# A change to a kernel

A Trainium2 kernel in raw Bass. Each change is traced through the code before it is run; then its result is given, and at the end why.

## The inputs

From the reference program:

~~~python
D_MODEL = 1024
BATCH = 1
SEQ = 256
DEPTH = 1
CHUNK = 64
Q_BLOCK = 128
SB_HEADS = 8
SB_HEAD_DIM = 64
SB_WIDTH = SB_HEADS * SB_HEAD_DIM
RW_HEADS = 8
RW_HEAD_DIM = 64
RW_WIDTH = RW_HEADS * RW_HEAD_DIM
W_LORA = 64
A_LORA = 64
G_LORA = 128
GN_EPS = RW_HEAD_DIM * 1e-5
N_BRANCH = 2
SB_COLS = 3 * SB_WIDTH
RW_COLS = 3 * RW_WIDTH + W_LORA + A_LORA + G_LORA
GATE_COLS = N_BRANCH * D_MODEL
IN_COLS = SB_COLS + RW_COLS + GATE_COLS
D_FF = ((8 * D_MODEL + 3 * 256 - 1) // (3 * 256)) * 256
RMS_EPS = 1e-6
D_MIX = D_MODEL
POOL_WIDTH = D_MIX // 4
POOL_WINDOWS = (2, 4, 8, 16)
N_POOL_GROUPS = len(POOL_WINDOWS)
POOL_GROUP_DIM = POOL_WIDTH // N_POOL_GROUPS
SSD_WIDTH = D_MIX - POOL_WIDTH
SSD_HEAD_DIM = 64
SSD_HEADS = SSD_WIDTH // SSD_HEAD_DIM
SSD_GROUPS = 4
SSD_HEADS_PER_GROUP = SSD_HEADS // SSD_GROUPS
SSD_STATE = 128
SSD_CONV = 4
SSD_CHUNK = 128
SSD_CONV_DIM = SSD_WIDTH + 2 * SSD_GROUPS * SSD_STATE
N_EXPERT_GROUPS = 4
EXPERTS_PER_GROUP = 8
TOP_K = 2
def setup_inputs(seed=0):
    out = dict(first_inputs(seed))
    for name, value in second_inputs(seed + 1).items():
        if name != "x":
            out[name + "_2"] = value
    return out
def setup_inputs(seed=0):
    import zlib
    import numpy as np
    out = dict(_drawn_inputs(seed))
    spreads = {}
    factors = {'lnx_b': 3.911, 'conv_b_2': 3.17, 'b_group_2': 8.0, 'b_router_2': 4.998, 'd_skip_2': 3.068}
    for name, (base, spread) in spreads.items():
        noise = np.random.default_rng([zlib.crc32(name.encode()), seed]).standard_normal(out[name].shape)
        drawn = base * np.exp(spread * noise) if base else spread * noise
        out[name] = __import__('jax').numpy.asarray(drawn.astype(out[name].dtype))
    for name, factor in factors.items():
        out[name] = (out[name] * factor).astype(out[name].dtype)
    return out
~~~

## The kernel

This version passes the check below. Parts that the changes do not touch are left out, as marked.

~~~python
import numpy as np
import concourse.bass as bass
from concourse import mybir
from contextlib import ExitStack
F32 = mybir.dt.float32
F32R = mybir.dt.float32r
U8 = mybir.dt.uint8
I32 = mybir.dt.int32
ALU = mybir.AluOpType
ACT = mybir.ActivationFunctionType
AX = mybir.AxisListType
P = 128
SEQ = 256
NT = SEQ // P
D = 1024
KD = D // P
# ... lines 17 to 41 left out
EF = 512
KE = EF // P
BIG = 1e30
SLOT = 4096
CAP = 64
# ... lines 47 to 59 left out
CONST, NCONST = const_layout()
# ... lines 61 to 63 left out
    same = (i // CH) == (j // CH)
# ... lines 65 to 112 left out
PAR = [
# ... lines 114 to 120 left out
    for rows in PAR:
# ... lines 122 to 129 left out
def plan_banks():
    o = [("par", 0)] + [("hT", 0, kk) for kk in range(4)]
    for mm in RW_ORDER:
# ... lines 133 to 139 left out
    for mm in range(2):
# ... lines 141 to 143 left out
    both = [(i, q) for i in range(NT) for q in range(2)]
# ... lines 145 to 182 left out
ADA_LATE = (6, 7, 8, 9)
# ... lines 184 to 186 left out
NORM1, RW, PROJ, PREP, TOKENS, WKV, GATES, MERGE, POST1, FFN, DOWN, PROJ2, CONV, SCAN, MIXED, MOE = range(16)
BUFFERS = [
# ... lines 189 to 211 left out
    ("mgh", KD * SEQ, MERGE, POST1), ("sil", 2 * SEQ, FFN, FFN), ("dno", NT * D, DOWN, DOWN),
    ("xn2", NT * D, DOWN, PROJ2),
    ("u", NT * POOL, PROJ2, SCAN), ("sz", NT * SSD, PROJ2, MIXED), ("xraw", MX * SEQ, PROJ2, CONV),
    ("xs", MX * SEQ, PROJ2, SCAN), ("band", GRP * (SEQ + P), PROJ2, CONV), ("wp", P, PROJ2, SCAN),
    ("dif", 2 * SEQ, CONV, SCAN), ("dt", 32, CONV, SCAN), ("dtmp", 32, CONV, SCAN), ("da", 32, CONV, SCAN),
    ("acs", 48, CONV, SCAN), ("ea", 32, CONV, SCAN),
# ... lines 218 to 228 stand in the diff
PLACED = {
    "xn0": 0, "kr": 0, "hrw2": 0, "hi0": 0, "mixT": 0, "sa": 0, "ac": 1024, "first_junk": 2048, "qk": 2048,
    "gm": 2048, "xde": 2048, "ew13_1": 2048, "dec": 2816, "az": 4096, "hrw1": 4096, "hi1": 4096, "xtok": 5888,
    "psi": 6144, "ew13_0": 6144, "rz": 7168, "yo": 7424, "dd": 7680, "fT": 8192, "hrw0": 8192, "hh3": 8192,
    "mgh": 8192, "xs": 8192, "xx": 8704, "phi": 9728, "v": 10240, "gates1": 10240, "ew2_3": 10240, "up": 10752,
    "npost": 11264, "xraw": 11776, "xc": 11776, "rT": 12288, "ktok": 12288, "gates2": 12288, "ew2_1": 12288,
    "vT": 13312, "ddT": 13312, "mo": 13312, "hl3": 13312, "orwh": 13312, "cbm": 13312, "fh": 13824, "zb": 14336,
    "hl0": 14336, "st": 14336, "ew2_2": 14336, "btk": 15104, "osbh": 15360, "band": 15360, "wua": 16384, "b": 16384,
    "y": 16384, "ys": 16384, "rt": 16384, "lora": 16896, "hh2": 16896, "onew": 16896, "gT": 17408, "posq": 17408,
    "oneT": 17472, "gate": 17728, "lg": 17792, "dif": 17920, "xn3": 17920, "gup": 18432, "kh": 18432,
# ... lines 239 to 246 stand in the diff
def place(limit):
    at = {name: (PLACED[name], PLACED[name] + w) for name, w, _, _ in BUFFERS}
    for a, _, first, last in BUFFERS:
        for b, _, f, l in BUFFERS:
# ... lines 251 to 255 left out
def build(nc, A, out):
    BANK = plan_banks()
    ctx = ExitStack()
    with ctx:
        sems = {}
        def S(name):
            if name not in sems:
                sems[name] = ctx.enter_context(nc.semaphore(name))
            return sems[name]
        start = {}
        def sb(name, shape, dt=F32):
            start[name] = -(-nc.sbuf_base // 32) * 32
            return ctx.enter_context(nc.sbuf_tensor(name, shape, dt))
        def rounded(name, shape, buffer, words=0):
            return nc.alloc_sbuf_tensor_at(name, [P] + shape, F32R, offset=start[buffer] + 4 * words)
        con = sb("con", [P, NCONST])
# ... lines 272 to 277 left out
        ring = sb("ring", [P, RING, SLOT])
        words = nc.sbuf_bytes_remaining // 4 - 16
        arena = sb("arena", [P, words])
        where = place(words)
        bank = [ctx.enter_context(nc.psum_tensor(f"bank{b}", [P, 512], F32)) for b in range(8)]
# ... lines 283 to 302 left out
        def B(name, *dims):
            a, b = where[name]
            ap = arena[:, a:b]
            if len(dims) == 1:
                return ap.rearrange("p (a b) -> p a b", a=dims[0])
            if len(dims) == 2:
                return ap.rearrange("p (a b c) -> p a b c", a=dims[0], b=dims[1])
            if len(dims) == 3:
# ... lines 311 to 317 stand in the diff
            ("rT", 4), ("lora", 2), ("a", 4), ("lw", 4), ("kk", 4), ("cum", 4), ("qk", 8), ("v", NT)))
        nmr = B("nmr")
        kr = B("kr", PAIRS, NT, 2)
        az, rz = B("az", HEADS), B("rz", HEADS)
        vp, zb = B("vp", NT, HEADS), B("zb", NT, HEADS)
        btok, ktok = B("btok", NT), B("ktok", NT)
        modp = {c: (junk[:, 512 * (c % 2):512 * (c % 2) + 512] if c in ADA_LATE else B("modp", 2)[:, c % 2])
                for c in ADA_EARLY + ADA_LATE}
        gm, dd, ddT, xx, up, tk = (B(n, NT, HEADS) for n in ("gm", "dd", "ddT", "xx", "up", "tk"))
# ... lines 327 to 336 left out
        hT_lo, ring_lo = rounded("h_low", [KD, SEQ], "hT"), rounded("ring_low", [RING, SLOT], "ring")
        merged_hi = rounded("merged_high", [KD, SEQ], "arena", where["mgh"][0])
        merged_lo = [rounded(f"merged_low{n}", [4, SEQ], "arena", where[f"gates{n}"][0]) for n in range(2)]
        u, sz, xraw, xs, band = B("u", NT), B("sz", NT), B("xraw", MX), B("xs", MX), B("band", GRP)
        wp, dif = B("wp", 2), B("dif", 2)
        dtr, dtmp, da = (B(n, NT)[:, :, 0:SH] for n in ("dt", "dtmp", "da"))
# ... lines 343 to 351 stand in the diff
        one, oneT = rounded("one_r", [NT, 2 * P], "arena", where["one"][0]), rounded("one_turned", [SEQ], "arena", where["oneT"][0])
        x_hi, x_lo = (rounded(n, [NT, D], "arena", where[b][0]) for n, b in (("x_high", "xh"), ("x_low", "xn3")))
        y_hi = [rounded(f"y_high{n}", [512], "arena", where[b][0] + EF)[:, :] for n, b in enumerate(("sa", "ac"))]
        a = CONST["gram_mask"][0]
        y_out = con[:, a:a + D].rearrange("p (n c) -> p n c", n=2)
        y_lo = rounded("y_low", [2, 512], "con", a)
# ... lines 358 to 383 left out
        for c, last in enumerate((("qk", 1), ("qk", 3), ("v", 1))):
# ... lines 385 to 395 left out
        stream("sb_out", [(0, cols(A["w_sb_out"][0], 0, D))], ("sem", "sb_used", 1))
# ... lines 397 to 425 left out
        for n, (key, parts, last) in enumerate(W):
# ... lines 427 to 458 left out
            else:
                filled(eng, last)
        WHOLE_NORM = {0: 1, 1: 2, 2: 3, 6: 4}
# ... lines 462 to 467 stand in the diff
                for two in ([base[:, n * SLOT:(n + 1) * SLOT] for n in range(2)], [B(f"ew13_{n}") for n in range(2)])]
# ... lines 469 to 474 stand in the diff
        out_tok = out[0].rearrange("(i p) d -> p i d", p=P)
        block = ctx.enter_context(nc.Block())
        @block.sync
        def _(sp):
            sp.dma_start(xres[:, :, :], x_tok).then_inc(S("x_in"), 16)
            def parameters(t):
                a = 0
                for name, r in PAR[t]:
                    src = A[name].rearrange("x y z -> (x y z)") if len(A[name].shape) == 3 else \
                        A[name].rearrange("x y -> (x y)")
                    sp.dma_start(parrow[a:a + r, t, :], src.rearrange("(r c) -> r c", c=P)).then_inc(S(f"par_in{t}"), 16)
                    a += r
            parameters(0)
            sp.dma_start(con[:, 0:P], A["consts"][:, 0:P]).then_inc(S("ident_in"), 16)
            freed_by = {}
            def bcast(dst, src, n):
                return sp.dma_start(dst, src.partition_broadcast(P)).then_inc(S(n), 16)
            for n, (key, parts, last) in enumerate(W):
                r = n % RING
                if n == 2:
                    sp.dma_start(con[:, P:NCONST], A["consts"][:, P:NCONST]).then_inc(S("con_in"), 16)
                    for t in range(1, NPAR):
                        parameters(t)
                if n == 3:
                    sp.dma_start(wua[0:64, :], A["w_up"][0]).then_inc(S("small_in"), 16)
                    sp.dma_start(wua[64:128, :], A["a_up"][0]).then_inc(S("small_in"), 16)
                    sp.dma_start(gup[:, :], A["g_up"][0]).then_inc(S("small_in"), 16)
                    sp.dma_start(B("lvlf"), A["levels"]).then_inc(S("lvl_in"), 16)
                if key == ("ada", 3):
                    bcast(dtb, A["dt_bias_2"][0], "router_in")
                    sp.dma_start(wgr[:, :, 0:EG], A["w_group_2"][0].rearrange("(p k) c -> p k c", p=P)).then_inc(S("router_in"), 16)
                    sp.dma_start(wgr[:, :, EG:36], A["w_router_2"][0].rearrange("(p k) c -> p k c", p=P)).then_inc(S("router_in"), 16)
# ... lines 507 to 512 left out
                for c0, src in parts:
                    k, w = src.shape[1], src.shape[2]
                    dst = ring[:, r, c0:c0 + k * w].rearrange("p (k c) -> p k c", k=k)
                    if key in PACED:
                        for q in range(4):
                            if q:
                                filled(sp, PACED[key][q - 1])
                            sp.dma_start(dst[:, 2 * q:2 * q + 2, :], src[:, 2 * q:2 * q + 2, :]).then_inc(slot_full[r], 16)
                    else:
                        sp.dma_start(dst, src).then_inc(slot_full[r], 16)
                if key == ("ada", 0):
                    sp.wait_ge(S("bk_bar"), 1)
                    bcast(g1, A["b_ada_2"][0, 2 * D:3 * D], "gate_in")
                    bcast(g2, A["b_ada_2"][0, 5 * D:6 * D], "gate_in")
# ... lines 527 to 537 stand in the diff
                             w2_d[:, bass.ds(e, 1), 2 * c:2 * c + 2, :].rearrange("p e k c -> p (e k) c")
                             ).then_inc(w2_full[q][c], 16)
            sp.wait_ge(S("gms"), NT)
            drained(sp, ("pm",))
            for x in (1, 0):
                if x == 0:
                    for c in range(KE // 2):
                        for y in range(2):
                            load_w2(1, 1, c, y)
# ... lines 547 to 574 stand in the diff
                        sp.wait_ge(S("y_out"), 2 * i + n + 1)
                        sp.dma_start(out_tok[:, i, n * 512:(n + 1) * 512], xres[:, i, n * 512:(n + 1) * 512]).then_inc(S("stored"), 16)
            sp.wait_ge(S("stored"), 16 * 2 * NT)
        @block.tensor
        def _(pe):
# ... lines 580 to 646 left out
            def to_columns(t):
                rows = sum(r for _, r in PAR[t])
                pe.wait_ge(S(f"par_in{t}"), 16 * len(PAR[t]))
                ps = write(pe, ("par", t))
                nc.tensor.transpose(ps[:, 0:rows], parrow[0:rows, t, :], ident[0:rows, 0:rows]).then_inc(*full(("par", t)))
            def lora_out():
# ... lines 653 to 655 left out
                for j in range(2):
                    two = [write(pe, (key, j)) for key in ("lw", "la")]
                    for h in range(2):
                        for n in range(2):
# ... lines 660 to 662 left out
                            if h:
                                last.then_inc(*full((("lw", "la")[n], j)))
                pe.wait_ge(S("lora"), 2)
                for j in range(2):
# ... lines 667 to 670 left out
                    last.then_inc(*full(("lg", j)))
# ... lines 672 to 794 left out
            for j in range(2):
                gate_ps = write(pe, ("ga", j))
                for h in range(4 * j, 4 * j + 4, 2):
# ... lines 798 to 805 left out
                    two = [write(pe, ("l", h + e)) for e in range(2)]
# ... lines 807 to 829 left out
            both = [(i, q) for i in range(NT) for q in range(2)]
# ... lines 831 to 1168 left out
            for i in range(NT):
                pe.wait_ge(S("ys"), i + 1)
# ... lines 1171 to 1206 left out
            last.then_inc(*full(("rt",)))
# ... lines 1208 to 1218 left out
            keep_busy(bank[spare_bank], 2)
            for b in range(8):
                uses = max(t for bb, t in BANK.values() if bb == b) + 1
                pe.wait_ge(bank_free[b], uses)
# ... lines 1223 to 1229 stand in the diff
                for i in range(NT):
                    for n in range(2):
                        mm(bank[2 * i + n][:, 0:512], ident, xres[:, i, n * 512:(n + 1) * 512], start=True, stop=False,
                           skip_group_check=True)
            def gather(half, b0):
                for k in range(4 * half, 4 * half + 4):
# ... lines 1236 to 1240 left out
                    if k % 2:
                        last.then_inc(S("gathered"), 1)
            def both(b, x):
                return bank[b][x * CAP:(x + 1) * CAP, 0:512]
            def hidden(p, q, quads):
                pe.wait_ge(S("hg"), quads * 4)
                if not isinstance(p, int) or p > 0:
# ... lines 1248 to 1259 stand in the diff
                for f in range(KE):
                    last = nc.tensor.transpose(bank[6][:, f * P:(f + 1) * P], ac[:, 0, f * P:(f + 1) * P], ident)
                last.then_inc(S("turns"), 1)
            def turn_weights(q, quads):
                pe.wait_ge(S("onew"), quads)
                for i in range(NT):
                    last = nc.tensor.transpose(bank[7][:, i * P:(i + 1) * P], onew[:, i, q, :], ident)
                last.then_inc(S("w_turns"), 1)
            def expert_out(p, q, turn):
                pe.wait_ge(S("ac_turned"), p + 1)
                for c in range(KE // 2):
                    pe.wait_ge(w2_full[q][c], turn * 32 + 32)
# ... lines 1272 to 1278 stand in the diff
                    last.then_inc(S("w2_used"), 1)
            def combine(p):
                pe.wait_ge(S("y_low"), p * 2 + 2)
# ... lines 1282 to 1290 left out
            pe.wait_ge(S("one"), 1)
# ... lines 1292 to 1295 left out
            with pe.If(many < 1):
# ... lines 1297 to 1301 left out
                with pe.Fori(0, EP // 2 - 1) as it:
                    p = it * 2 + 1
                    hidden(p, 1, it + 1)
                    pe.wait_ge(S("one"), it + 2)
# ... lines 1306 to 1325 left out
                keep_busy(bank[6], 3)
                combine(EP - 1)
            with pe.Else():
                clear_sums()
                with pe.Fori(0, EP // 2) as two:
# ... lines 1331 to 1343 stand in the diff
                                for f in range(KE):
                                    last = nc.tensor.transpose(bank[4 + 2 * i][:, f * P:(f + 1) * P],
                                                               ac[:, i, f * P:(f + 1) * P], ident)
                                last.then_inc(S("turns"), 1)
                            for c in range(KE // 2):
                                pe.wait_ge(w2_full[q][c], two * 32 + 32)
                            for i in range(NT):
# ... lines 1351 to 1357 stand in the diff
                                    last.then_inc(*((S("w13_used"), 4) if i == 0 else (S("w2_used"), 2)))
        @block.scalar
        def _(act):
            A_ = nc.scalar.activation
            def bcast(dst, src, n):
                return act.dma_start(dst, src.partition_broadcast(P)).then_inc(S(n), 16)
# ... lines 1364 to 1395 left out
            def high_half(n, a):
# ... lines 1397 to 1402 left out
                A_(high_of(n)[:, f], ring[:, r, f], ACT.Copy).then_inc(S("high"), 1)
# ... lines 1404 to 1420 left out
            A_(hT_hi[0][:, :, :], hT[:, :, :], ACT.Copy).then_inc(S("h0_high"), 1)
# ... lines 1422 to 1429 left out
            for j in RW_ORDER:
# ... lines 1431 to 1441 left out
                elif j == 3:
# ... lines 1443 to 1449 left out
                    for jj in range(2):
                        ps = filled(act, ("lg", jj))
                        A_(gT[:, 2 * jj:2 * jj + 2, :].rearrange("p a b -> p (a b)"), ps[:, :], ACT.Copy).then_inc(*free(("lg", jj)))
# ... lines 1453 to 1464 left out
            A_(lw, lw, ACT.Exp, scale=DECAY).then_inc(S("e_exc"), 1)
# ... lines 1466 to 1485 left out
            def to_tokens(i):
                ps = filled(act, ("tok", i, 0))
                A_(zb[:, i, :, DH:P], ps[:, :].rearrange("p (h d) -> p h d", h=HEADS), ACT.Copy).then_inc(*free(("tok", i, 0)))
                ps = filled(act, ("tok", i, 1))
                A_(btok[:, i, :], ps[:, :], ACT.Copy).then_inc(*free(("tok", i, 1)))
# ... lines 1491 to 1500 left out
            def ada_rows(c):
                ps = filled(act, ("ad", c))
                dst, src = modp[c], ps[:, :]
                if c in SPREAD_CHUNKS:
                    dst, src = dst.rearrange("p (k q) -> p q k", k=KD), src.rearrange("p (q k) -> p q k", k=KD)
                A_(dst, src, ACT.Copy).then_inc(*free(("ad", c)))
            for p in range(PAIRS):
# ... lines 1508 to 1510 left out
                A_(osb[:, p, :], ps[:, 0:SEQ], ACT.Copy).then_inc(*free(("o", p)))
            both = [(i, q) for i in range(NT) for q in range(2)]
# ... lines 1513 to 1515 left out
            for lv in range(1, LEVELS):
                for i, q in both:
                    ps = filled(act, ("x", i, lv, q))
                    A_(xx[:, i, 4 * q:4 * q + 4, :], four(ps, CH), ACT.Copy).then_inc(*free(("x", i, lv, q)))
                ada_rows(ADA_EARLY[lv + 1])
            for i, q in both:
                ps = filled(act, ("w1", i, q))
                A_(zb[:, i, 4 * q:4 * q + 4, 0:DH], four(ps, CH), ACT.Copy).then_inc(*free(("w1", i, q)))
# ... lines 1524 to 1542 left out
            A_(osb_hi[:, :, :], osb, ACT.Copy).then_inc(S("osb_high"), 1)
# ... lines 1544 to 1553 left out
            A_(orw_hi[:, :, :], orw, ACT.Copy).then_inc(S("orw_high"), 1)
# ... lines 1555 to 1557 left out
            for dm in range(KD):
                act.wait_ge(S("merged"), dm + 1)
                A_(merged_hi[:, dm, :], gates[dm], ACT.Copy).then_inc(S("merged_high"), 1)
# ... lines 1561 to 1564 left out
            pre_norm(2, lambda i: act.wait_ge(S("x_new"), i + 1), junk)
# ... lines 1566 to 1570 left out
            for f in range(KF):
# ... lines 1572 to 1575 left out
                if f % 2:
                    drained(act, ("ff", f - 1))
                    drained(act, ("ff", f))
                    A_(fh[:, f - 1:f + 1, :], fT[:, f - 1:f + 1, :], ACT.Copy).then_inc(S("f_high"), 1)
# ... lines 1580 to 1583 left out
            def bank_square(i, half):
                ps = filled(act, ("dn", i, half))
                next_square()
                A_(junk[:, 0:512], ps[:, :], ACT.Square, accum_out=ss[3][:, 2 * i + half:2 * i + half + 1]).then_inc(S("sq"), 1)
            def tile_square(i):
                act.wait_ge(S("x_new"), 2 + i + 1)
                next_square()
                A_(junk, xres[:, i, :], ACT.Square, accum_out=ss[4][:, i:i + 1]).then_inc(S("sq"), 1)
            def tile_root(n, i):
                act.wait_ge(S("tile_ms"), 2 * i + (n - 3) + 1)
                A_(sd[n][:, i:i + 1], ms[n][:, i:i + 1], ACT.Sqrt).then_inc(S("tile_sd"), 1)
# ... lines 1595 to 1620 left out
            act.dma_start(band, A["bands"].rearrange("p (g t) -> p g t", g=GRP)).then_inc(S("pool_in"), 16)
            for g in range(GRP):
                act.dma_start(wp[64 * (g % 2):64 * (g % 2) + 64, g // 2, :], A["w_pool_2"][0, g]).then_inc(S("pool_in"), 16)
# ... lines 1624 to 1665 left out
            for i in range(NT):
                for a in range(2):
                    ps = filled(act, ("xt", i, a))
                    w = 512 if a == 0 else 256
                    A_(xtok[:, i, 512 * a:512 * a + w], ps[:, 0:w], ACT.Copy).then_inc(*free(("xt", i, a)))
            ps = filled(act, ("bt",))
            A_(btk, ps[:, :], ACT.Copy).then_inc(*free(("bt",)))
            ada_rows(7)
            for a in range(2):
                ps = filled(act, ("cst", a))
                A_(st[:, 384 * a:384 * a + 384], ps[:, 0:384], ACT.Copy).then_inc(*free(("cst", a)))
# ... lines 1677 to 1689 left out
            def last_root(i):
# ... lines 1691 to 1694 left out
                A_(sd[5][:, i:i + 1], ms[5][:, i:i + 1], ACT.Sqrt).then_inc(S("tile_sd"), 1)
# ... lines 1696 to 1703 left out
            def x_high(i):
                act.wait_ge(S("xn"), 6 + i + 1)
                A_(x_hi[:, i, :], xn[3][:, i, :], ACT.Copy).then_inc(S("x_high"), 1)
            last_root(0)
            x_high(0)
            act.wait_ge(S("mod_last"), 1)
            last_columns(0)
# ... lines 1711 to 1717 stand in the diff
            A_(rtb[1][:, 0:NT], rtb[1][:, 0:NT], ACT.Exp).then_inc(S("v_exp"), 1)
            act.wait_ge(S("crowded"), 1)
            many = act.value_load(crowded[0:1, 0:1])
            with act.If(many < 1):
                def gathered(t, half, b):
                    act.wait_ge(S("gathered"), t * 4 + (2 * half + 1))
                    for k2 in range(2):
                        k = 4 * half + k2
                        ins = A_(hg[:, k, :], bank[b][:, k2 * SEQ:(k2 + 1) * SEQ], ACT.Identity, bias=modc[:, 24 + k:25 + k],
                                 scale=modc[:, 32 + k:33 + k])
                    ins.then_inc(S("hg"), 1)
                def silu(p):
                    act.wait_ge(S("w13_used"), p * 4 + 4)
# ... lines 1731 to 1737 stand in the diff
                        A_(y_hi[n], y_out[:, n, :], ACT.Copy).then_inc(S("y_high"), 1)
                def pair(p):
                    silu(p)
                    turned(p)
# ... lines 1742 to 1745 left out
                with act.Fori(0, EP // 2 - 1) as it:
                    p = it * 2 + 1
                    silu(p)
                    gathered(it + 1, 0, 4)
                    turned(p)
# ... lines 1751 to 1758 stand in the diff
                            act.wait_ge(S("hidden"), it * 8 + (4 * x + 2 * i + 2))
# ... lines 1760 to 1766 stand in the diff
                act.wait_ge(S("summed"), i + 1)
                for n in range(2):
                    next_square()
                    A_(square_out[:, 0:512], bank[2 * i + n][:, :], ACT.Square, accum_out=ss[6][:, 2 * i + n:2 * i + n + 1]
# ... lines 1771 to 1774 left out
            act.dma_start(out_tok[:, 1, 512:D], xres[:, 1, 512:D]).then_inc(S("stored"), 16)
        @block.gpsimd
        def _(pool):
            pool.wait_ge(S("csil"), 1)
            nc.gpsimd.tensor_copy(cb, csil.unsqueeze(2).to_broadcast([P, KD, 32])).then_inc(S("cb"), 1)
# ... lines 1780 to 1805 left out
        def _(dve):
# ... lines 1807 to 1815 left out
            def inverse_root(n, halves):
# ... lines 1817 to 1823 left out
                V.tensor_scalar(ms[n][:, 0:NT], src, 1.0 / D, EPS, ALU.mult, ALU.add).then_inc(S("ms"), 1)
                dve.wait_ge(S("sd"), WHOLE_NORM[n])
                link(V.reciprocal(rstd[n][:, 0:NT], sd[n][:, 0:NT]))
            def pre_norm(n, s, spread=False):
                inverse_root(n, 1)
                for i in range(NT):
                    dst, src = xn[s][:, i, :], xres[:, i, :]
                    if spread:
                        dst, src = dst.rearrange("t (k p) -> t k p", k=KD), src.rearrange("t (p k) -> t k p", k=KD)
                    V.tensor_scalar(dst, src, rstd[n][:, i:i + 1], None, ALU.mult).then_inc(S("xn"), 1)
# ... lines 1834 to 1842 left out
            def transposed_low(s, scale, bias):
                for kk in range(4):
# ... lines 1845 to 1847 left out
                    two = slice(2 * kk, 2 * kk + 2)
# ... lines 1849 to 1896 left out
            for n, j in enumerate(RW_ORDER):
                ps = filled(dve, ("rw", j))
                dve.wait_ge(S("rw_own"), n + 1)
                for h in range(2):
                    m = 2 * j + h
                    dst = shifted(m)[:, 1:SEQ]
# ... lines 1903 to 1910 left out
                if j == 3:
# ... lines 1912 to 1918 left out
                    link(V.tensor_copy(lvl[:, :], B("lvlf")))
                    dve.wait_ge(S("con_in"), 16)
                    for jj in range(2):
                        drained(dve, ("lw", jj))
# ... lines 1923 to 1997 left out
            def ada_sum(c):
                ps = filled(dve, ("as", c))
                if c in SPREAD_CHUNKS:
                    o, k0 = 64 * (c % 2), 8 * (c // 2)
# ... lines 2002 to 2010 left out
            both = [(i, q) for i in range(NT) for q in range(2)]
# ... lines 2012 to 2154 left out
                dve.wait_ge(S("tile_sd"), 2 * i + 1)
# ... lines 2156 to 2160 left out
            def normed(i):
                dve.wait_ge(S("sq"), squares + 3 * i + 3)
                V.tensor_scalar(ms[4][:, i:i + 1], ss[4][:, i:i + 1], 1.0 / D, EPS, ALU.mult, ALU.add).then_inc(S("tile_ms"), 1)
                dve.wait_ge(S("tile_sd"), 2 * i + 2)
# ... lines 2165 to 2167 left out
            def tile_low(i, half):
                t = slice(i * P, (i + 1) * P)
                for c in (2 * half, 2 * half + 1):
# ... lines 2171 to 2178 left out
                    two = slice(2 * c, 2 * c + 2)
# ... lines 2180 to 2253 left out
            def skip_and_diagonal(i):
                link(V.tensor_tensor(by_head(ys[:, i]), by_head(xtok[:, i]), cast(dsk.unsqueeze(2), P, SH, DH), ALU.mult))
                for a in range(2):
# ... lines 2257 to 2259 left out
                    V.tensor_tensor(ys[:, i, f], ys[:, i, f], ps[:, 0:w], ALU.add).then_inc(*free(("yd", i, a)))
                for a in range(2):
                    drained(dve, ("yd", i, a))
            def gated_norm(i):
# ... lines 2264 to 2271 left out
                V.tensor_tensor(yg, yg, cast(gss[:, g].unsqueeze(2), P, GRP, GW), ALU.mult).then_inc(S("ys"), 1)
# ... lines 2273 to 2301 left out
            for i in range(NT):
                for n in range(2):
                    f = slice(512 * n, 512 * n + 512)
                    ps = filled(dve, ("mx", i, n))
                    V.tensor_tensor(gated, ps[:, :], g1[:, f], ALU.mult).then_inc(*free(("mx", i, n)))
# ... lines 2307 to 2323 left out
                V.tensor_scalar(ms[5][:, i:i + 1], ss[5][:, i:i + 1], 1.0 / D, EPS, ALU.mult, ALU.add).then_inc(S("tile_ms"), 1)
                dve.wait_ge(S("tile_sd"), 2 * NT + i + 1)
                link(V.reciprocal(rstd[5][:, i:i + 1], sd[5][:, i:i + 1]))
                V.tensor_scalar(xn[3][:, i, :].rearrange("t (k p) -> t k p", k=KD), xres[:, i, :].rearrange("t (p k) -> t k p", k=KD),
# ... lines 2328 to 2334 stand in the diff
                            ALU.add).then_inc(*free(("rt",)))
            drained(dve, ("rt",))
            def first_max(hot, vals, best, rev, n, keep):
# ... lines 2338 to 2350 left out
            V.tensor_tensor(ex_g, lg[:, :, 0:EG], cast(best_g.unsqueeze(2), P, NT, EG), ALU.subtract).then_inc(S("g_shift"), 1)
# ... lines 2352 to 2383 left out
            V.tensor_tensor(one_flat, slot, of_quad(posq, 0), ALU.is_equal).then_inc(S("one"), 1)
            drained(dve, ("rk",))
            V.tensor_scalar(crowded[:, :], most, CAP + 0.5, None, ALU.is_gt).then_inc(S("crowded"), 1)
# ... lines 2387 to 2393 left out
            V.tensor_tensor(gate, hot1, cast(top.unsqueeze(2), P, NT, EXPERTS), ALU.mult).then_inc(S("gate"), 1)
            dve.wait_ge(S("gate"), 1)
# ... lines 2396 to 2403 left out
            with dve.If(many < 1):
                def choose(t):
                    dve.wait_ge(S("gathered"), t * 4)
                    dve.wait_ge(S("onew"), t)
                    V.tensor_tensor(one_flat, slot, of_quad(posq, t), ALU.is_equal).then_inc(S("one"), 1)
                def weigh(t):
                    dve.wait_ge(S("one"), t + 1)
                    if not isinstance(t, int) or t > 0:
                        dve.wait_ge(S("w_turns"), t * 2)
                    V.tensor_tensor(onew_flat, one_flat.bitcast(F32), of_quad(gateq, t), ALU.mult).then_inc(S("onew"), 1)
                def gathered(t, half, b):
                    dve.wait_ge(S("gathered"), t * 4 + (2 * half + 2))
# ... lines 2416 to 2420 left out
                def activate(p):
                    dve.wait_ge(S("sa"), p + 1)
                    V.tensor_tensor(by_row(ac[:, 0, :]), in_rows(sa[:, 0, :]), in_rows(bank[7][:, :]), ALU.mult).then_inc(S("ac"), 1)
                def weights_turned(p):
                    dve.wait_ge(S("w_turns"), p + 1)
                    V.tensor_reduce(slot_gate, bank[7][:, 0:SEQ], AX.X, ALU.add)
                    V.tensor_scalar(oneT[:, :], bank[7][:, 0:SEQ], 0.0, None, ALU.is_gt).then_inc(S("w_turned"), 1)
# ... lines 2428 to 2465 left out
            with dve.Else():
                with dve.Fori(0, EP) as it:
                    for x in range(2):
                        for i in range(NT):
                            dve.wait_ge(S("sa"), it * 4 + (2 * x + i + 1))
                            V.scalar_tensor_tensor(by_row(ac[:, i, :]), in_rows(sa[:, i, :]), gate[:, i, bass.ds(it * 2 + x, 1)],
                                                   in_rows(bank[5 + 2 * i][:, :]), ALU.mult, ALU.mult).then_inc(S("act_out"), 1)
                dve.wait_ge(S("w2_used"), 2 * EP)
                for i in range(NT):
                    for n in range(2):
                        f = slice(512 * n, 512 * n + 512)
                        V.tensor_tensor(gtmp, bank[2 * i + n][:, :], g2[:, f], ALU.mult).then_inc(S("scaled"), 1)
                        dve.wait_ge(S("scaled"), 4 * i + 2 * n + 1)
                        V.tensor_tensor(bank[2 * i + n][:, :], xres[:, i, f], gtmp, ALU.add).then_inc(S("scaled"), 1)
                        dve.wait_ge(S("scaled"), 4 * i + 2 * n + 2)
                V.memset(rs[0:1, 0:1], 0.0).then_inc(S("summed"), NT)
            dve.wait_ge(S("fin_in"), 16)
            for i in range(NT):
# ... lines 2484 to 2486 left out
                V.tensor_scalar(ms[6][:, i:i + 1], ms[6][:, i:i + 1], 1.0 / D, EPS, ALU.mult, ALU.add).then_inc(S("ms"), 1)
# ... lines 2488 to 2517 left out
~~~

## The check

Each version is built for the chip and then run in the instruction-level simulator with its race detector on. The run must end, and the outputs must be finite and agree with the reference within bounds. A version can fail by a data race, a semaphore race, a deadlock, NaN or inf, wrong values, a read of memory that it has not written, or a refusal by the build. The simulator fills memory that was never written with NaN and refuses most reads of bytes that still belong to an earlier tile.

## Change 1, to the kernel above

~~~diff
--- before.py
+++ after.py
@@ -218,11 +218,11 @@
     ("dec", NT * SH * P, SCAN, SCAN), ("cbm", NT * GRP * P, SCAN, SCAN), ("xtok", NT * SSD, SCAN, SCAN),
     ("btk", GRP * P, SCAN, SCAN), ("xc", NT * SSD, SCAN, SCAN), ("xde", SSD, SCAN, SCAN), ("st", SSD, SCAN, SCAN),
     ("yo", SSD, SCAN, SCAN), ("ys", NT * SSD, SCAN, MIXED), ("ysq", NT * SSD, SCAN, MIXED),
-    ("mixT", KD * SEQ, CONV, MIXED), ("gtmp", 512, MOE, MOE),
+    ("mixT", KD * SEQ, CONV, MIXED), ("ew13_2", SLOT // 2, MOE, MOE),
     ("xn3", NT * D, MIXED, MOE), *[(f"ew13_{n}", SLOT, MIXED, MOE) for n in range(2)],
     *[(f"ew2_{n}", SLOT // 2, MIXED, MOE) for n in range(4, 6)], ("sa", 2 * EF, MOE, MOE), ("ac", 2 * EF, MOE, MOE),
-    ("acT", 2 * EF, MOE, MOE), ("lg", NT * 36, MOE, MOE), ("rt", 8 * 64, MOE, MOE), ("gate", 64, MOE, MOE),
-    ("rs", 64, MOE, MOE), ("fin", D, MOE, MOE), ("posq", 64, MOE, MOE), ("gateq", 64, MOE, MOE),
+    ("acT", EF, MOE, MOE), ("lg", NT * 36, MOE, MOE), ("rt", 8 * 64, MOE, MOE), ("gate", 64, MOE, MOE),
+    ("rs", 64, MOE, MOE), ("posq", 64, MOE, MOE), ("gateq", 64, MOE, MOE),
     ("xh", NT * D, MOE, MOE), ("one", 4 * P, MOE, MOE), ("onew", 4 * P, MOE, MOE), ("oneT", SEQ, MOE, MOE),
     *[(f"ew2_{n}", SLOT // 2, MIXED, MOE) for n in range(4)],
 ]
@@ -239,8 +239,8 @@
     "gates3": 18432, "acs": 18432, "ea": 18480, "da": 18512, "dtmp": 18544, "dt": 18576, "parrow": 18944, "u": 18944,
     "vp": 19456, "hh0": 19456, "hi2": 19456, "ew2_5": 19968, "a": 21504, "btok": 21504, "ew2_0": 22016, "bh": 22528,
     "cum": 23552, "gates0": 23552, "hh1": 23552, "dno": 23552, "wp": 23552, "sz": 24064, "xh": 24064, "tmp": 24576,
-    "g1": 25600, "lw": 25600, "gtmp": 26112, "g2": 26624, "lvlf": 26624, "junk": 27648, "bon": 27648, "fin": 27648,
-    "osb": 28672, "kk": 28672, "fpost": 28672, "ysq": 28672, "one": 28672, "acT": 29184, "modp": 29696, "xn1": 29696,
+    "g1": 25600, "lw": 25600, "one": 26112, "g2": 26624, "lvlf": 26624, "junk": 27648, "bon": 27648, "ew13_2": 27648,
+    "osb": 28672, "kk": 28672, "fpost": 28672, "ysq": 28672, "acT": 29696, "modp": 29696, "xn1": 29696,
     "xn2": 29696, "ew2_4": 30208, "kT": 30720, "tk": 20480, "orw": 30720, "ry": 31232, "sil": 31744, "cb": 32256,
     "gateq": 32256, "rs": 32320, "nmr": 32512,
 }
@@ -311,7 +311,8 @@
                 return ap.rearrange("p (a b c d) -> p a b c d", a=dims[0], b=dims[1], c=dims[2])
             return ap
         junk, first_junk, parrow, cb = B("junk"), B("first_junk"), B("parrow", NPAR), B("cb", KD)
-        g1, g2, wua, gup, npost, fpost, fin = (B(n) for n in ("g1", "g2", "wua", "gup", "npost", "fpost", "fin"))
+        g1, g2, wua, gup, npost, fpost = (B(n) for n in ("g1", "g2", "wua", "gup", "npost", "fpost"))
+        fin = B("xh")[:, D:2 * D]
         xn = [B(f"xn{n}", NT) for n in range(4)]
         osb, gT, bon, tmp, bh, kh, kT, vT, bT = (B(n, 4) for n in ("osb", "gT", "bon", "tmp", "bh", "kh", "kT", "vT", "b"))
         rT, lora, aT, lw, kkT, cum, qk, vtok = (B(n, d) for n, d in (
@@ -343,9 +344,10 @@
         acs, ea = B("acs", 3), B("ea", 2)
         dec, cbm = B("dec", NT, SH), B("cbm", NT, GRP)
         xtok, btk, xc, xde, st, yo = B("xtok", NT), B("btk"), B("xc", NT), B("xde"), B("st"), B("yo")
-        ys, ysq, mixT, gtmp = B("ys", NT), B("ysq", NT), B("mixT", KD), B("gtmp")
+        ys, ysq, mixT, gtmp = B("ys", NT), B("ysq", NT), B("mixT", KD), B("xn3")[:, 2 * EF:3 * EF]
         gated, mixed_junk = B("ysq")[:, 0:512], B("ysq")[:, 512:512 + D]
-        sa, ac, acT = B("sa", NT), B("ac", NT), B("acT", NT, KE)
+        sa, ac = B("sa", NT), B("ac", NT)
+        acT = [B("acT", KE), B("xn3")[:, 0:EF].rearrange("p (f t) -> p f t", f=KE)]
         lg, gate, rs = B("lg", NT), B("gate", NT), B("rs")
         posq, gateq, onew, square_out = B("posq"), B("gateq"), B("onew", NT, 2), B("xh")[:, 0:D]
         hg = hT
@@ -462,6 +464,7 @@
         EP = EXPERTS // 2
         LEADING = 4
         w13_full = [S(f"w13_full{c}") for c in range(KD // 2)]
+        w13_head = [S(f"w13_head{q}") for q in range(2)]
         w2_full = [[S(f"w2_full{q}{c}") for c in range(KE // 2)] for q in range(2)]
         base = ring[:, :, :].rearrange("p r w -> p (r w)")
         w13s = [[x.rearrange("p (k c) -> p k c", k=4) for x in two]
@@ -469,6 +472,11 @@
         w2s = [[[base[:, 2 * SLOT + c * SLOT // 2:2 * SLOT + (c + 1) * SLOT // 2] for c in range(2)], [B(f"ew2_{4 + c}") for c in range(2)]],
                [[B(f"ew2_{2 * x + c}") for c in range(2)] for x in range(2)]]
         w2s = [[[c.rearrange("p (k c) -> p k c", k=2) for c in x] for x in q] for q in w2s]
+        head_odd = B("ew13_2", 2)
+        def w13_rows(odd, x, k0, k1):
+            if odd and x == 0 and k1 <= 2:
+                return head_odd[:, k0:k1, :]
+            return w13s[x][k0 // 4][:, k0 % 4:k0 % 4 + k1 - k0, :]
         w13_d = A["w13_2"][0].rearrange("e (p k) c -> p e k c", p=P)
         w2_d = A["w2_2"][0].rearrange("e (p k) c -> p e k c", p=P)
         x_tok = A["x"][0].rearrange("(i p) d -> p i d", p=P)
@@ -527,11 +535,13 @@
                     sp.dma_start(b_perm, A["b_ada_2"][0, 3 * D:5 * D].rearrange("(s p k) -> p s k", s=2, k=KD)
                                  ).then_inc(S("gate_in"), 16)
                 freed_by[r] = last
-            def load_w13(p, c, x):
-                e = p * 2 + x
-                sp.dma_start(w13s[x][c // 2][:, 2 * (c % 2):2 * (c % 2) + 2, :],
-                             w13_d[:, bass.ds(e, 1), 2 * c:2 * c + 2, :].rearrange("p e k c -> p (e k) c")
-                             ).then_inc(w13_full[c], 16)
+            def load_w13(p, c, x, odd, rows=(0, 2), landed=None):
+                e, (r0, r1) = p * 2 + x, rows
+                dst = w13_rows(odd, x, 2 * c + r0, 2 * c + r1)
+                if landed is None:
+                    landed = w13_head[odd] if (c, x) == (0, 0) else w13_full[c]
+                sp.dma_start(dst, w13_d[:, bass.ds(e, 1), 2 * c + r0:2 * c + r1, :].rearrange("p e k c -> p (e k) c")
+                             ).then_inc(landed, 16)
             def load_w2(p, q, c, x):
                 e = p * 2 + x
                 sp.dma_start(w2s[q][x][c],
@@ -547,28 +557,35 @@
                     for r in range(RING):
                         filled(sp, freed_by[r])
                 for c in range(KD // 2):
-                    load_w13(0, c, x)
+                    load_w13(0, c, x, 0)
                 for c in range(KE // 2):
                     load_w2(0, 0, c, x)
-            def next_w13(p):
+            sp.wait_ge(S("tile_sd"), 3 * NT)
+            load_w13(1, 0, 0, 1)
+            def next_w13(p, odd, prev, last=False):
                 for c in range(KD // 2):
+                    rows, both_x = (0, 2), (0, 1)
+                    if c == 0 and prev is not None:
+                        sp.wait_ge(S("w13_used"), prev * 4 + 1)
+                        load_w13(p + 1, 0, 0, odd)
                     sp.wait_ge(S("w13_used"), p * 4 + (c + 1))
-                    for x in range(2):
-                        load_w13(p + 1, c, x)
+                    for x in both_x:
+                        load_w13(p + 1, c, x, odd, rows)
             def next_w2(p, q, used):
                 for c in range(KE // 2):
                     sp.wait_ge(S("w2_used"), used + (c + 1))
                     for x in range(2):
                         load_w2(p + 2, q, c, x)
-            with sp.Fori(0, LEADING // 2) as it:
+            for p in range(LEADING):
+                next_w13(p, (p + 1) % 2, p - 1 if p else None)
+                next_w2(p, p % 2, 2 * p)
+            next_w13(LEADING, 1, LEADING - 1)
+            def next_two(it, last=False):
                 for q in range(2):
-                    next_w13(it * 2 + q)
-                    next_w2(it * 2 + q, q, it * 4 + 2 * q)
-            next_w13(LEADING)
+                    next_w13(it * 2 + (LEADING + 1 + q), q, it * 2 + (LEADING + q), last and q == 1)
+                    next_w2(it * 2 + (LEADING + q), q, it * 4 + 2 * (LEADING + q))
             with sp.Fori(0, EP // 2 - 1 - LEADING // 2) as it:
-                for q in range(2):
-                    next_w13(it * 2 + (LEADING + 1 + q))
-                    next_w2(it * 2 + (LEADING + q), q, it * 4 + 2 * (LEADING + q))
+                next_two(it)
             for i in range(NT):
                 for n in range(2):
                     if (i, n) != (1, 1):
@@ -1223,7 +1240,7 @@
             def clear_sums():
                 pe.wait_ge(S("zero"), 1)
                 for b in range(4):
-                    mm(bank[b][:, 0:512], rs[0:1, 0:1].to_broadcast([1, P]), gtmp[0:1, 0:512], start=True, stop=False,
+                    mm(bank[b][:, 0:512], rs[0:1, 0:1].to_broadcast([1, P]), con[0:1, 0:512], start=True, stop=False,
                        skip_group_check=True)
             def residual_sums():
                 pe.wait_ge(S("x_new"), 6)
@@ -1248,12 +1265,15 @@
                     pe.wait_ge(S("ac_turned"), p)
                     pe.wait_ge(S("w_turned"), p)
                 for c in range(KD // 2):
-                    pe.wait_ge(w13_full[c], p * 32 + 32)
+                    if c == 0:
+                        pe.wait_ge(w13_head[q], quads * 16)
+                    per = 16 if c == 0 else 32
+                    pe.wait_ge(w13_full[c], p * per + per)
                     for k in (2 * c, 2 * c + 1):
                         for half in range(2):
                             for x in range(2):
                                 last = mm(both(6 + half, x), hg[:, k, (2 * q + x) * CAP:(2 * q + x + 1) * CAP],
-                                          w13s[x][k // 4][:, k % 4, half * EF:(half + 1) * EF], start=(k == 0), stop=(k == KD - 1))
+                                          w13_rows(q, x, k, k + 1)[:, 0, half * EF:(half + 1) * EF], start=(k == 0), stop=(k == KD - 1))
                     last.then_inc(S("w13_used"), 1)
             def turn_ac(p):
                 pe.wait_ge(S("ac"), p + 1)
@@ -1272,7 +1292,7 @@
                     for n in range(2):
                         for f in (2 * c, 2 * c + 1):
                             for x in range(2):
-                                last = mm(both(4 + n, x), acT[:, 0, f, x * CAP:(x + 1) * CAP],
+                                last = mm(both(4 + n, x), acT[0][:, f, x * CAP:(x + 1) * CAP],
                                           w2s[q][x][f // 2][:, f % 2, n * 512:(n + 1) * 512], start=(f == 0), stop=(f == KE - 1))
                         if c == KE // 2 - 1 and n == 0:
                             last.then_inc(S("y_first"), 1)
@@ -1331,13 +1351,15 @@
                     for q in range(2):
                         it = two * 2 + q
                         for c in range(KD // 2):
-                            pe.wait_ge(w13_full[c], it * 32 + 32)
+                            per = 16 if c == 0 else 32
+                            pe.wait_ge(w13_full[c], it * per + per)
+                        pe.wait_ge(w13_head[q], two * 16 + 16)
                         for x in range(2):
                             for i in range(NT):
                                 for half in range(2):
                                     for k in range(KD):
                                         last = mm(bank[4 + 2 * i + half][:, 0:512], hT[:, k, i * P:(i + 1) * P],
-                                                  w13s[x][k // 4][:, k % 4, half * EF:(half + 1) * EF], start=(k == 0), stop=(k == KD - 1))
+                                                  w13_rows(q, x, k, k + 1)[:, 0, half * EF:(half + 1) * EF], start=(k == 0), stop=(k == KD - 1))
                                     last.then_inc(S("hidden"), 1)
                             for i in range(NT):
                                 pe.wait_ge(S("act_out"), it * 4 + (2 * x + i + 1))
@@ -1351,7 +1373,7 @@
                                 pe.wait_ge(S("turned"), it * 4 + (2 * x + i + 1))
                                 for n in range(2):
                                     for f in range(KE):
-                                        last = mm(bank[2 * i + n][:, 0:512], acT[:, i, f, :],
+                                        last = mm(bank[2 * i + n][:, 0:512], acT[i][:, f, :],
                                                   w2s[q][x][f // 2][:, f % 2, n * 512:(n + 1) * 512],
                                                   start=False, stop=False, skip_group_check=True)
                                 if x == 1:
@@ -1711,7 +1733,6 @@
             last_root(1)
             last_columns(1)
             x_high(1)
-            bcast(fin, A["final_norm_w"], "fin_in")
             act.wait_ge(S("g_shift"), 1)
             A_(rtb[0][:, 0:NT * EG], rtb[0][:, 0:NT * EG], ACT.Exp).then_inc(S("g_exp"), 1)
             act.wait_ge(S("v_gap"), 1)
@@ -1731,7 +1752,7 @@
                     A_(sa[:, 0, :], bank[6][:, :], ACT.Silu).then_inc(S("sa"), 1)
                 def turned(p):
                     act.wait_ge(S("turns"), p + 1)
-                    A_(acT[:, 0, :, :], bank[6][:, :].rearrange("p (f t) -> p f t", f=KE), ACT.Copy).then_inc(S("ac_turned"), 1)
+                    A_(acT[0][:, :, :], bank[6][:, :].rearrange("p (f t) -> p f t", f=KE), ACT.Copy).then_inc(S("ac_turned"), 1)
                 def slots_out(p):
                     for n in range(2):
                         act.wait_ge(S("y_slots"), p * 2 + (n + 1))
@@ -1751,8 +1772,12 @@
                     gathered(it + 1, 1, 4)
                     slots_out(p)
                     pair(it * 2 + 2)
+                act.wait_ge(S("gathered"), 2 * EP)
+                bcast(fin, A["final_norm_w"], "fin_in")
                 pair(EP - 1)
             with act.Else():
+                act.wait_ge(S("gathered"), 4)
+                bcast(fin, A["final_norm_w"], "fin_in")
                 with act.Fori(0, EP) as it:
                     for x in range(2):
                         for i in range(NT):
@@ -1760,7 +1785,7 @@
                             A_(sa[:, i, :], bank[4 + 2 * i][:, :], ACT.Silu).then_inc(S("sa"), 1)
                         for i in range(NT):
                             act.wait_ge(S("turns"), it * 4 + (2 * x + i + 1))
-                            A_(acT[:, i, :, :], bank[4 + 2 * i][:, :].rearrange("p (f t) -> p f t", f=KE), ACT.Copy
+                            A_(acT[i][:, :, :], bank[4 + 2 * i][:, :].rearrange("p (f t) -> p f t", f=KE), ACT.Copy
                                ).then_inc(S("turned"), 1)
             load_root(2)
             for i in range(NT):
@@ -2328,7 +2353,6 @@
                                 rstd[5][:, i:i + 1], None, ALU.mult).then_inc(S("xn"), 1)
             last_columns(1)
             x_low(0)
-            V.memset(gtmp[0:1, 0:512], 0.0)
             V.memset(rs[0:1, 0:1], 0.0).then_inc(S("zero"), 1)
             ps = filled(dve, ("rt",))
             V.tensor_tensor(lg, ps[:, 0:NT * 64].rearrange("p (i c) -> p i c", i=NT)[:, :, 0:36], cast(rbias.unsqueeze(1), P, NT, 36),
~~~

### Trace

1. The hunks, in order.
   - BUFFERS: `gtmp` and `fin` go, `ew13_2` (2048 words, MOE) comes, and `acT` halves to 512.
   - PLACED: `one` moves to 26112, `ew13_2` goes to 27648, and `acT` goes to 29696.
   - Views: `fin` becomes `xh[:, D:2*D]`, `gtmp` becomes `xn3[1024:1536]`, and `acT` becomes a list of `acT` and `xn3[0:512]`.
   - New semaphores `w13_head[0..1]`, the view `head_odd`, and the selector `w13_rows`.
   - SP: `load_w13` and `next_w13` are rewritten, pair 1's head is preloaded, and the first four pairs are unrolled.
   - PE: `clear_sums` reads `con`. `hidden` and the Else loop wait on `w13_head` and on a smaller count for chunk 0. The `acT` indices change.
   - ACT: the `fin` load moves behind `gathered`, and the `acT` writes are re-indexed.
   - DVE: the memset of `gtmp` goes.

2. Placement. `one` is 4*128 = 512 words, 26112..26624, and `g2` starts at 26624. `g2` ends at 27648 if its width is D. `ew13_2` covers 27648..29696, `acT` 29696..30208, and `ew2_4` starts at 30208. These ranges abut without overlapping. `ysq` (28672..30208, MIXED) overlaps `ew13_2`. The preload waits for `tile_sd` at 6, and the second `last_root` signal follows the DVE statistics `ms[5]` of tile 1, which come after the uses of `gated` in `ysq`. The late `modp` rows live in `junk`; their last readers are in omitted lines, so nothing is claimed about them.

3. `fin` in the upper half of `xh`. The gather reads `x_hi`, which is that memory. In the If branch, ACT waits for `gathered` at 2*EP = 32. There are EP/2 = 8 quads with 4 increments each, so 32 is the last gather. The Else branch waits for 4, its single gather. `square_out` uses only `xh[0:D]`, disjoint from `fin`. This holds.

4. `gtmp` and the second `acT` in `xn3`. Both are used only in the Else branch. `x_lo` is read by the gather. ACT waited for `gathered` at 4 before writing `acT[1]`, and DVE writes `gtmp` only after `w2_used` reaches 2*EP. The halves 0..512 and 1024..1536 do not meet. `clear_sums` multiplies a zero `rs` by `con[0:1, 0:512]`, loaded constants, in place of a zeroed `gtmp`; finite constants still give 0. Nothing fails here.

5. SP semaphores at the start. `load_w13(0, c, x, 0)` gives `w13_head[0]` 16 from (c=0, x=0), and `w13_full[0]` 16 from x=1. The other chunks get 32. PE expects `w13_full[0] >= p*16+16` and `w13_head[0] >= quads*16`, which is 16 at pair 0. These agree. Then `load_w13(1, 0, 0, 1)` starts DMA A: expert 2, rows 0..1, into `head_odd`, `w13_head[1]` += 16.

6. Does `next_w13` skip the head that is already loaded? First trip: `next_w13(0, 1, None)`. At c = 0, `prev is not None` is false, SP waits `w13_used >= 1`, and then runs `for x in both_x`. `both_x` is `(0, 1)` and is never altered; `rows` stays `(0, 2)`. So x = 0 calls `load_w13(1, 0, 0, 1, (0, 2))`. That is DMA B: the same expert, the same destination `head_odd[:, 0:2, :]`, and the same `w13_head[1]` += 16. The head is loaded twice.

7. Does anything order A against B? SP never waits on `w13_head[1]`. `w13_used >= 1` says PE finished chunk 0 of pair 0, which waited on `w13_head[0]` and `w13_full[0]`, not on A. Both DMAs are issued by SP, but the Trainium skill's DMA page says two DMAs through the same engine or queue are not ordered in their writes; only the completion semaphore orders them. So two writes to 27648..29696 have no ordering between them.

8. Does PE read while B writes? Pair 1 runs `hidden(p, 1, it + 1)` with it = 0, so it waits `w13_head[1] >= 16`. A alone can satisfy that. The other wait, `w13_full[0] >= 32`, is met by pair 1's x = 1 load, a third DMA issued after B; its completion does not prove B's writes landed. PE then reads `w13_rows(1, 0, k, k+1)`, that is `head_odd`, for k = 0, 1. B's write and PE's read of the same bytes are unordered.

9. Next trips. `next_w13(1, 0, 0)`: SP waits `w13_used >= 1` and loads pair 2's head, moving `w13_head[0]` from 16 to 32. It then waits `w13_used >= 5` and loads it again, reaching 48. Pair 2 in quad 2 needs 32, so the second copy is again not covered. `next_w13(2, 1, 1)`: `w13_head[1]` is already headed to 32 from A and B. Pair 3's wait is `>= 32`, so it can be met before its own head arrives. Only the later x = 1 load stands in the way, and step 8 shows that it proves nothing about the head. In a middle trip such as pair 7, the odd semaphore's expected 64 was already reached by earlier duplicate loads. For the last pair, 15, the wait is 128, while the duplicates bring the total to 256.

10. Do these also spoil values? The duplicate carries identical bytes, and its issue is before the x = 1 load that PE awaits, so in a usual timing the head is present. No deadlock follows either, since every count is too large, never too small. The counts also make `w13_head[1] >= 16` satisfiable from two overlapping DMAs, as the DMA page warns for two in flight on one semaphore. That is a semaphore fault beside the memory one.

11. The old `w13_full[0]` counts: x = 1 only, 16 per pair, against `p * 16 + 16`; this agrees. Chunks 1..3 get 32 against `p * 32 + 32`, also agreeing. SP loop coverage: pairs 1..5 come from the unrolled part plus `next_w13(LEADING, ...)`. The loop of 8 - 1 - 2 = 5 trips gives 6..15. The parity passed at it = 0, q = 0 is pair 6, odd 0, which is right.

12. Weighing. Layout, `fin`, `gtmp` and `acT` hold on the printed lines. The certain defect is the doubled head load: `both_x` never drops x = 0 at c = 0. It is met first at DMA B, issued over DMA A with no wait on `w13_head[1]`, and then at PE's read in pair 1. The ambiguous `w13_head` wait comes slightly later and is the second candidate. The forecast is a failure by a data race on `head_odd`.

Verdict before the run: it fails with a data race (chance of passing: 4 in 100).

### Result

The version failed with a data race.

~~~text
RaceCondition: Single-core race (core 0)
WRITE(arena) without proper synchronization with prior op WRITE(arena) that updates w13_head1 to 16, but this WRITE only waited on w13_head1 >= 0. Both are SDMA packets (numbered per (queue, engine) ring, over the whole run, in the order their producers registered them): prior is packets on HWDGE queue of SP (qSPDynamicHW) engines 0,1,2,3,4,5,6,7,8,9,10,11,12,13,14,15 (#137 on engine 0); current is packets on HWDGE queue of SP (qSPDynamicHW) engines 0,1,2,3,4,5,6,7,8,9,10,11,12,13,14,15 (#138 on engine 0): same ring (engine 0), but no packet from #137 up to (not including) #138 carries DMB or  [cut]
Prior Instruction I-299 :  SP DMACopy wait:S[tile_sd]>=6 out=[dt.float32@arena_set+27648:[[33152, 128], [1, 2048]]] in=[dt.float32@in_w13_2_set+2097152:[[8192, 128], [1, 2048]]] queue=qSPDynamicHW mode=Copy oob_is_err=True cce_op=AluOpType.bypass single_packet=False ant_dge_precooked=True  update:S[w13_head1]+=16
Current Instruction I-301 :  SP DMACopy wait:S[w13_used]>=1 out=[dt.float32@arena_set+27648:[[33152, 128], [1, 2048]]] in=[dt.float32@in_w13_2_set+2097152:[[8192, 128], [1, 2048]]] queue=qSPDynamicHW mode=Copy oob_is_err=True cce_op=AluOpType.bypass single_packet=False ant_dge_precooked=True  update:S[w13_head1]+=16
~~~

## Trying a fix

Steps 6 and 7 found this fault. I-299 is the preload `load_w13(1, 0, 0, 1)`; I-301 is the x = 0 load in `next_w13(0, 1, None)`, after `w13_used` >= 1. Both write arena+27648. Chunk 0 must load only x = 1 there, for every pair. The message is cut.

~~~diff
--- before.py
+++ after.py
@@ -565,5 +565,5 @@
             def next_w13(p, odd, prev, last=False):
                 for c in range(KD // 2):
-                    rows, both_x = (0, 2), (0, 1)
+                    rows, both_x = (0, 2), (0, 1) if c else (1,)
                     if c == 0 and prev is not None:
                         sp.wait_ge(S("w13_used"), prev * 4 + 1)
~~~

Each head is now loaded once: pair 0 at the start, pair 1 by the preload, pairs 2 to 15 behind `prev * 4 + 1`. Each `w13_head` then reaches 16 per pair of its parity, 128 in all, matching `quads * 16` and `two * 16 + 16`; `w13_full[0]` keeps 16 per pair. Too low a count would deadlock, but none shows. The chief risk is a second fault in left-out lines, around the moved `fin`, `gtmp` or `acT`. Chance of passing: 88 in 100.

The patched version passed the check.

The run confirms that one load of each head is enough and that the waits on `w13_head` and `w13_full` are met; the patched version was not run on a chip. The patch cures the fault: it adds no wait and gives up no overlap and no part of the change. The moves of `fin`, `gtmp` and `acT` stand in the version that passed, but no run tested them alone, and `gtmp` and the second `acT`, used only in the Else branch, were tested only if the run took that branch.

## Why change 1 failed

One queue does not order two DMA writes to the same bytes. The Trainium skill's page on DMA says that the second must be issued after the first one's full completion count has been waited for; that wait may also stand on another engine whose signal the issuer then awaits. Before the change each load was issued once, and from pair 1 on it stood behind a `w13_used` count that PE reached only after waiting for the load before it.

On a chip this pair is likely harmless. The two writes carry the same bytes. The page also says a semaphore increment lands after every earlier write of its SDMA engine, and PE waits in `w13_full[0]` for the later x = 1 load, also 128 partitions and so 16 engines. Not run on a chip.

The trace in hindsight. The forecast was right. Steps 6 and 7 decided it, and both hold: the unaltered `both_x` and the missing wait on `w13_head[1]`.

Step 8 is false in "its completion does not prove B's writes landed". By the DMA page, an increment lands only after all earlier writes of that engine, and both loads use 16 engines, so a full `w13_full[0] >= 32` does cover B on a chip. Step 9 repeats this in "it proves nothing about the head" and in "so the second copy is again not covered". The last sentence of step 8 and "then at PE's read in pair 1" in step 12 rest on the same error.

The surplus counts hold on recount: 256 against 128 for the last odd pair, 64 already reached before pair 7. The patched version has neither the duplicates nor the surplus.

Step 2 left the readers of the late `modp` rows open because of left-out lines, and took the end of `ysq` partly from such lines. The passing run raises no complaint there.

To carry over. When a change preloads part of a buffer ahead of a loop, check that the loop's own trips skip that part, and count the increments per trip against the consumer's wait.
